# A change to a kernel

A Trainium2 kernel in raw Bass. Each change is traced through the code before it is run; then its result is given, and at the end why.

## The inputs

From the reference program:

~~~python
D_MODEL = 2048
BATCH = 1
SEQ = 256
DEPTH = 1
MIX_WIDTH = D_MODEL
ATTN_HEAD_DIM = 64
ATTN_WIDTH = MIX_WIDTH // 2
ATTN_HEADS = ATTN_WIDTH // ATTN_HEAD_DIM
DILATION_PATTERNS = ((128, 1), (512, 4), (2048, 16))
QBLK = 128
GLA_WIDTH = MIX_WIDTH - ATTN_WIDTH
GLA_HEADS = 4
GLA_KEY_WIDTH = GLA_WIDTH // 2
GLA_HEAD_DK = GLA_KEY_WIDTH // GLA_HEADS
GLA_HEAD_DV = GLA_WIDTH // GLA_HEADS
GLA_GATE_RANK = 16
GLA_GATE_TAU = 16.0
GLA_CHUNK = 64
FFN_HIDDEN = -(-(8 * D_MODEL) // (3 * 256)) * 256
REL_BUCKETS = 32
REL_MAX_DISTANCE = 1024
NORM_EPS = 1e-6
IN_SIZES = (ATTN_WIDTH, ATTN_WIDTH, ATTN_WIDTH,
            GLA_KEY_WIDTH, GLA_KEY_WIDTH, GLA_WIDTH, GLA_WIDTH, 2 * GLA_GATE_RANK)
IN_WIDTH = 3 * ATTN_WIDTH + 2 * GLA_KEY_WIDTH + 2 * GLA_WIDTH + 2 * GLA_GATE_RANK
RET_HEADS = 4
RET_QK_DIM = 64
RET_V_DIM = 128
RET_WIDTH = RET_HEADS * RET_V_DIM
RET_CHUNK = 128
RET_COLS = 2 * RET_HEADS * RET_QK_DIM + 2 * RET_WIDTH
RWKV_HEADS = 8
RWKV_A_RANK = 96
def setup_inputs(seed=0):
    out = dict(first_inputs(seed))
    for name, value in second_inputs(seed + 1).items():
        if name != "x":
            out[name + "_2"] = value
    return out
def setup_inputs(seed=0):
    import zlib
    import numpy as np
    out = dict(_drawn_inputs(seed))
    spreads = {}
    factors = {'attn_norm_w': 2.85,
     'gla_gate_b_fwd': 4.306,
     'gla_gate_b_bwd': 4.354,
     'gla_norm_w': 6.629,
     'ffn_norm_w': 3.98,
     'rwkv_w_up_2': 64.0,
     'rwkv_a0_2': 8.0,
     'rwkv_k_k_2': 200.0,
     'rwkv_k_a_2': 8.0,
     'rwkv_ln_w_2': 64.0,
     'rwkv_ln_b_2': 200.0,
     'ffn_conv_b_2': 31.779,
     'norm_mix_2': 4.142,
     'norm_ffn_2': 12.69}
    for name, (base, spread) in spreads.items():
        noise = np.random.default_rng([zlib.crc32(name.encode()), seed]).standard_normal(out[name].shape)
        drawn = base * np.exp(spread * noise) if base else spread * noise
        out[name] = __import__('jax').numpy.asarray(drawn.astype(out[name].dtype))
    for name, factor in factors.items():
        out[name] = (out[name] * factor).astype(out[name].dtype)
    return out
~~~

## The kernel

This version passes the check below. Parts that the changes do not touch are left out, as marked.

~~~python
from contextlib import ExitStack
import math
import numpy as np
import concourse.bass as bass
from concourse import mybir
ALU = mybir.AluOpType
ACT = mybir.ActivationFunctionType
AX = mybir.AxisListType.X
F32 = mybir.dt.float32
R32 = mybir.dt.float32r
ds = bass.ds
P = 128
S = 256
ST = S // P
D = 2048
# ... lines 16 to 23 left out
GRANK = 16
# ... lines 25 to 35 left out
CH = 64
NCH = S // CH
LOADS = 4
UK, UN = 4, 512
# ... lines 40 to 97 left out
class Kit:
    def __init__(self, nc, ctx, ins, at):
        self.nc, self.ins, self.at = nc, ins, at
# ... lines 101 to 120 left out
        self.stat = sb("stat", [P, 64])
        self.modT = sb("modT", [P, 2 * KT])
        self.modcols = sb("modcols", [P, 6 * D // P])
        self.ps = ctx.enter_context(nc.psum_tensor("ps", [P, 8, 512], F32))
        self.weights_in = [self.sem(f"weights_in{i}") for i in range(LOADS)]
        self.w_hi, self.w_lo, self.a_hi, self.a_lo = (
            self.sem(n) for n in ("weights_hi", "weights_lo", "act_hi", "act_lo"))
        self.ada_w = [self.sem("ada_w0"), self.sem("ada_w1")]
        self.ada_acc, self.ada_sum, self.ada_out = (self.sem("ada_" + n) for n in ("acc", "sum", "out"))
        self.weights_used = self.sem("weights_used")
        self.pair_free = [self.sem(f"pair_free{i}") for i in range(2)]
        self.dve_order = self.sem("dve_order")
        self.act_order = self.sem("act_order")
        self.loaded = self.sem("loaded")
        self.x_added, self.added = self.sem("x_added"), 0
        self.down_sums, self.down_out = self.sem("down_sums"), 0
# ... lines 137 to 175 left out
    def cols(self, name, k):
        return self.col[:, COLS[name] + k:COLS[name] + k + 1]
    def dve(self, ins):
        self.dve_steps += 1
        ins.then_inc(self.dve_order, 1)
        self.nc.vector.wait_ge(self.dve_order, self.dve_steps)
# ... lines 182 to 185 left out
def flat(ap):
    return ap.rearrange("p a b -> p (a b)")
def load(kit, sp, l, i, src, split=None):
    if l >= LOADS:
        sp.wait_ge(kit.w_lo, (2 * (l - LOADS) + 2 if split is None else split) + 16 * i)
# ... lines 191 to 201 left out
def split_hi(kit, act, n, i, m=None):
    m = n if m is None else m
    act.wait_ge(kit.weights_in[(m // 2) % LOADS], 16 * (m // (2 * LOADS) + 1) + 32 * i)
    if n >= SPLITS:
        act.wait_ge(kit.weights_used, n - SPLITS + 1 + 16 * i)
    raw = raw_half(kit, m)
    kit.nc.scalar.activation(kit.slots(n, i)[0], raw, ACT.Copy).then_inc(kit.w_hi, 1)
def split_lo(kit, dve, n, i, m=None):
    dve.wait_ge(kit.w_hi, n + 1 + 16 * i)
    raw = raw_half(kit, n if m is None else m)
    hi, lo = kit.slots(n, i)
    kit.nc.vector.tensor_tensor(lo, raw, hi.bitcast(F32), ALU.subtract).then_inc(kit.w_lo, 1)
def multiply_block(kit, pe, x, form, j, n0, i, use, mid=None):
# ... lines 215 to 218 left out
    for u in range(8):
        n = n0 + u
        w_hi, w_lo = kit.slots(n, i)
        pe.wait_ge(kit.w_lo, n + 1 + 16 * i)
        for kk in range(2):
            k = 2 * u + kk
            a = kk * UN
            for m in range(3):
                for q in ((0, 1) if form == "rows" else (0, 2, 1, 3)):
# ... lines 228 to 240 left out
                    ins = nc.tensor.matmul(out, lhsT=lhsT, rhs=rhs, start=start and m == 0,
                                           stop=(k == KT - 1 and m == 2), skip_group_check=True)
        ins.then_inc(kit.weights_used, 1)
        if mid and u == 0:
            mid()
def run_turns(eng, start, turns, body):
# ... lines 247 to 249 left out
    elif turns - start == 1:
        body(start)
def bring_root(kit, col=33):
    kit.nc.scalar.activation(kit.stat[:, col:col + 1], kit.c("ones")[:, 0:1], ACT.Sqrt)
def rms_root(kit, act, r):
    act.wait_ge(kit.n_mean, r + 1)
    kit.nc.scalar.activation(kit.stat[:, 19:20], kit.stat[:, 19:20], ACT.Sqrt).then_inc(kit.n_rms, 1)
class Final:
    def __init__(self, kit, weight, down, wide, out):
# ... lines 259 to 264 stand in the diff
                                       ).then_inc(self.s_final, 1)
    def weighted(self, dve, t, n):
        dve.wait_ge(self.kit.x_added, self.down.added + n + 1)
        self.kit.nc.vector.tensor_tensor(self.wide[t][:, :], self.kit.x[:, t, 0:2 * UN], self.weight[:, 0:2 * UN], ALU.mult
                                         ).then_inc(self.s_wide, 1)
    def recip(self, dve, t):
        kit, stat = self.kit, self.kit.stat
        dve.wait_ge(kit.n_rms, 2 + t)
        kit.nc.vector.reciprocal(stat[:, 20 + t:21 + t], stat[:, 18 + t:19 + t]).then_inc(kit.s_recip, 1)
        dve.wait_ge(kit.s_recip, 3 + t)
    def added(self, dve, n):
        kit, nc, stat = self.kit, self.kit.nc, self.kit.stat
        if n == 0:
            dve.wait_ge(kit.loaded, self.down.loaded)
            self.weighted(dve, 0, n)
        elif n == 2:
            dve.wait_ge(self.down.s_square, 3)
            kit.dve(nc.vector.tensor_reduce(stat[:, 16:17], stat[:, 0:3], AX, ALU.add))
            nc.vector.tensor_scalar(stat[:, 18:19], stat[:, 16:17], 1.0 / D, NORM_EPS, ALU.mult, ALU.add
# ... lines 284 to 303 stand in the diff
        kit.nc.scalar.activation(at, at, ACT.Sqrt).then_inc(kit.n_rms, 1)
    def scale(self, act, t):
        wide = self.wide[t][:, :]
        act.wait_ge(self.kit.s_recip, 3 + t)
        act.wait_ge(self.s_wide, 1 + t)
        self.kit.nc.scalar.activation(wide, wide, ACT.Copy, scale=self.kit.stat[:, 20 + t:21 + t]).then_inc(self.s_finals, 1)
# ... lines 310 to 315 stand in the diff
        x = self.kit.x
        sp.wait_ge(self.s_finals, 1)
# ... lines 318 to 330 stand in the diff
def spread(kit, out, col):
    return kit.nc.tensor.transpose(out, col.broadcast_to([P, P]), kit.c("ident"))
def turn_sums(kit, acc, bank):
    for q in range(8):
        step = kit.nc.tensor.transpose(kit.ps[:, bank + q // 4, (q % 4) * P:(q % 4 + 1) * P], acc[:, q * P:(q + 1) * P],
                                       kit.c("ident"))
    return step
def reduce_sums(kit, a, bank):
    return kit.nc.vector.tensor_reduce(kit.modcols[:, ds(a, 8)], kit.ps[:, bank:bank + 2, :].rearrange(
        "p b (q n) -> p (b q) n", n=P), AX, ALU.add)
def add_bias(kit, a, count):
    b = COLS["b_ada_2"] + a
    cols = kit.modcols[:, a:a + count]
    kit.dve(kit.nc.vector.tensor_tensor(cols, cols, kit.col[:, b:b + count], ALU.add))
class Ada:
    def __init__(self, kit, w, acc, free=None):
        self.kit, self.w, self.acc, self.free = kit, w, acc, free
    def load(self, sp, lead, j, m):
        kit = self.kit
# ... lines 350 to 359 left out
        nc, kit = self.kit.nc, self.kit
# ... lines 361 to 373 left out
    def sums(self, pe, lead, j, bank=6):
        nc, kit = self.kit.nc, self.kit
# ... lines 376 to 382 left out
    def turned(self, pe, lead, j, bank=6):
        kit = self.kit
# ... lines 385 to 388 left out
    def reduced(self, dve, lead, j, bank=6):
        kit = self.kit
        dve.wait_ge(kit.ada_sum, lead + j)
        reduce_sums(kit, 8 * (lead - 1) + 8 * j, bank).then_inc(kit.ada_out, 1)
    def copy(self, dve, lead, j, bank=6):
        kit = self.kit
# ... lines 395 to 407 left out
def multiply_part(kit, pe, part, n, u, x_hi, x_lo, begun=None):
    nc, j = kit.nc, part.j
    w_hi, w_lo = kit.slots(n)
    per = UNIT // part.width
    for step in range(3 * per):
# ... lines 413 to 424 left out
        for q in ((0, 1) if part.form == "rows" else (0, 2, 1, 3)):
# ... lines 426 to 437 left out
            ins = nc.tensor.matmul(out, lhsT=lhsT, rhs=rhs, start=start and m == 0, stop=ends and m == 2,
                                   skip_group_check=True)
    ins.then_inc(kit.weights_used, 1)
def small_vectors(kit):
    ins = kit.ins
# ... lines 443 to 473 left out
class FirstMixer:
# ... lines 475 to 483 left out
        self.kit, self.mem, ins = kit, mem, kit.ins
# ... lines 485 to 509 left out
        for half in range(2):
# ... lines 511 to 525 left out
        kit.units = n
        kit.pairs = counts
# ... lines 528 to 571 left out
        self.R = t("token_scale", 112, [P, S])
        self.sc = t("attn_sc", 105, [P, 3, 4, ST])
        self.last = t("gla_last", 105.25, [P, 2, GH * NCH])
# ... lines 575 to 604 left out
    def sync(self, sp):
        kit, ins, nc = self.kit, self.kit.ins, self.kit.nc
# ... lines 607 to 611 left out
        for c in range(4):
            if c < 2:
                raw = kit.raw[:, c, :].rearrange("p (k n) -> p k n", k=UK)
                for h in range(2):
                    cols = slice(c * UN + h * UN // 2, c * UN + (h + 1) * UN // 2)
# ... lines 617 to 620 left out
            else:
                cols = slice(c * UN, (c + 1) * UN)
# ... lines 623 to 635 left out
        for l in range(4, len(srcs)):
# ... lines 637 to 657 left out
            if l == 52:
                sp.wait_ge(self.s_O, GH)
                for c in range(4):
                    cols = slice(c * UN, (c + 1) * UN)
# ... lines 662 to 668 left out
        kit = self.kit
# ... lines 670 to 672 left out
        elif k in (2, 6, 8, 12):
# ... lines 674 to 683 left out
        kit, nc = self.kit, self.kit.nc
# ... lines 685 to 716 left out
    def turn_pack(self, pe, n):
        kit = self.kit
        if n:
            pe.wait_ge(self.s_col, n)
        _, w, _ = self.packs[n]
# ... lines 722 to 728 left out
        kit, nc, ps = self.kit, self.kit.nc, self.kit.ps
# ... lines 730 to 800 left out
    def logits(self, pe, h):
        kit, nc, ps = self.kit, self.kit.nc, self.kit.ps
# ... lines 803 to 808 left out
        q, k, _ = self.qkv[h // 8]
# ... lines 810 to 817 left out
        kit, nc, ps = self.kit, self.kit.nc, self.kit.ps
# ... lines 819 to 827 left out
        kit, nc, ps = self.kit, self.kit.nc, self.kit.ps
# ... lines 829 to 844 left out
        bank, half = {(0, 0): (5, 0), (1, 1): (5, 1), (1, 0): (6, 0), (0, 1): (6, 1), (0, 2): (4, 0), (1, 2): (7, 0)}[d, n]
# ... lines 846 to 849 left out
        return self.kit.nc.tensor.matmul(self.update(d, n), lhsT=self.krow[pb:pb + CH, d, t, h * GK:(h + 1) * GK],
                                         rhs=self.gv[pb:pb + CH, t, h * GV:(h + 1) * GV], start=True, stop=True)
    def gla_products(self, pe, h):
        kit, nc, ps = self.kit, self.kit.nc, self.kit.ps
# ... lines 854 to 884 left out
        kit, nc, ps = self.kit, self.kit.nc, self.kit.ps
# ... lines 886 to 891 left out
        for both in zip(lower, upper):
# ... lines 893 to 899 left out
        kit = self.kit
# ... lines 901 to 904 left out
        kit, nc = self.kit, self.kit.nc
# ... lines 906 to 920 left out
        kit, nc, ps = self.kit, self.kit.nc, self.kit.ps
        stat = kit.stat
# ... lines 923 to 1033 left out
        kit, nc = self.kit, self.kit.nc
        half = int(p.name[-1]) * UN
# ... lines 1036 to 1050 left out
        kit = self.kit
# ... lines 1052 to 1056 left out
        kit, nc = self.kit, self.kit.nc
# ... lines 1058 to 1072 left out
    def pack_out(self, dve, n):
        _, w, at = self.packs[n]
        dve.wait_ge(self.s_packT, n + 1)
        self.kit.nc.vector.tensor_copy(self.kit.col[:, at:at + w], self.kit.ps[:, 6, 0:w]).then_inc(self.s_col, 1)
    def scaled_out(self, dve, p):
        kit, nc = self.kit, self.kit.nc
# ... lines 1079 to 1085 left out
        R = self.R[:, :].unsqueeze(1).broadcast_to([P, 4, S])
# ... lines 1087 to 1096 left out
        kit, nc = self.kit, self.kit.nc
# ... lines 1098 to 1103 left out
    def vector_side(self, dve, n):
        kit, nc, ps, stat = self.kit, self.kit.nc, self.kit.ps, self.kit.stat
# ... lines 1106 to 1121 left out
        if n == self.STACK + 1:
            lo = slice(2 * 2 * GRANK, P)
# ... lines 1124 to 1176 left out
        for half in range(2):
# ... lines 1178 to 1197 left out
        kit, nc = self.kit, self.kit.nc
# ... lines 1199 to 1201 left out
        kit, nc, ps = self.kit, self.kit.nc, self.kit.ps
# ... lines 1203 to 1214 left out
    def gates(self, dve, n):
        kit, nc = self.kit, self.kit.nc
        A, B, G, last = self.A, self.B, self.G, self.last
# ... lines 1218 to 1257 left out
        kit, nc, ps = self.kit, self.kit.nc, self.kit.ps
# ... lines 1259 to 1274 left out
        kit, nc = self.kit, self.kit.nc
# ... lines 1276 to 1282 left out
        kit, nc = self.kit, self.kit.nc
# ... lines 1284 to 1301 left out
    def glu_hi(self, act, n):
        kit, nc, stat = self.kit, self.kit.nc, self.kit.stat
# ... lines 1304 to 1311 left out
        if off < 2 and 0 <= c < 4:
            for k in range(4 * c + 2 * off, 4 * c + 2 * off + 2):
                act.wait_ge(self.s_g2T, k + 1)
                nc.scalar.activation(self.x_hi2[:, k, :], kit.ps[:, 4 + k % 4, 0:S], ACT.Identity,
                                     scale=kit.cols("ffn_norm_w", k)).then_inc(self.s_g2hi, 1)
# ... lines 1317 to 1319 left out
        if n == self.R2 + 4:
            act.wait_ge(self.s_R, 2)
            nc.scalar.activation(self.R[:, :], kit.ps[:, 7, 0:S], ACT.Copy).then_inc(self.s_Rout, 1)
    def glu_lo(self, dve, n):
        kit, nc, stat = self.kit, self.kit.nc, self.kit.stat
# ... lines 1325 to 1342 left out
class Glu:
    def __init__(self, kit, mixer, ada, act_out, tmp, w_gate, w_up, head_next):
        self.kit, self.mixer, self.ada, self.tmp, self.head_next = kit, mixer, ada, tmp, head_next
        self.w_gate, self.w_up, self.outf = w_gate, w_up, flat(act_out)
        self.first, self.uses, self.lead = kit.units, list(kit.pairs), kit.ada_groups
# ... lines 1348 to 1351 left out
        kit.units = self.first + 16 * self.turns
        kit.pairs = [u + self.turns for u in self.uses]
        self.down = None
# ... lines 1355 to 1363 left out
        kit, first = self.kit, self.first
# ... lines 1365 to 1375 left out
    def tensor(self, pe):
        kit, mixer, first, uses = self.kit, self.mixer, self.first, self.uses
        x = mixer.x_hi2, mixer.x_lo2
        def body(i, j, _, summed):
            mid = (lambda: self.ada.turned(pe, self.lead, j)) if summed else None
            if isinstance(i, int) and i == 0:
                for pair in range(2):
                    part = Part("T", None, 0, pair, 8, ())
                    pe.wait_ge(kit.pair_free[pair], uses[pair] + 1)
                    for u in range(8):
# ... lines 1386 to 1388 left out
                        pe.wait_ge(kit.w_lo, n + 1)
# ... lines 1390 to 1399 left out
        kit, first = self.kit, self.first
# ... lines 1401 to 1411 left out
    def vector(self, dve):
        kit, nc, first, uses = self.kit, self.kit.nc, self.first, self.uses
        R = self.mixer.R[:, :].unsqueeze(1).broadcast_to([P, 4, S])
        by_token = lambda ap: ap.rearrange("p (m s) -> p m s", m=4)
        pair = lambda j: by_token(flat(kit.ps[:, 2 * j:2 * j + 2, :]))
        def body(i, j, half, summed):
            for s in range(16):
# ... lines 1419 to 1426 left out
                if s == 8:
                    if begun:
                        dve.wait_ge(self.mixer.s_Rout, 2)
                    dve.wait_ge(kit.weights_used, first + 8 + 16 * i)
                    nc.vector.tensor_tensor(by_token(self.tmp), pair(0), R, ALU.mult).then_inc(kit.pair_free[0], 1)
            if half is None:
                self.down.first_lo(dve)
            dve.wait_ge(kit.weights_used, first + 16 + 16 * i)
            nc.vector.tensor_tensor(pair(1), pair(1), R, ALU.mult).then_inc(self.s_up, 1)
            dve.wait_ge(self.s_up, 1 + i)
            dve.wait_ge(self.s_silu, 1 + i)
            nc.vector.tensor_tensor(self.outf[:, ds(4 * S * i, 4 * S)], self.tmp, flat(kit.ps[:, 2:4, :]), ALU.mult
                                    ).then_inc(kit.pair_free[1], 1)
        self.in_turns(dve, body)
class Down:
    def __init__(self, kit, w, w_tiles, actT, head_next, final_w, final_src, ring, gate=None, ada=None, accs=(),
                 weighted=None, ext=None):
        self.kit, self.w, self.w_tiles, self.actT, self.head_next = kit, w, w_tiles, actT, head_next
        self.final_w, self.final_src, self.gate, self.ada, self.accs = final_w, final_src, gate, ada, accs
        self.hi, self.lo = ring
# ... lines 1447 to 1455 stand in the diff
            self.s_y = kit.sem("x_weighted")
        self.s_square = kit.sem("square_sums" if weighted else "square_sums_2")
        self.final = self.next = None
        self.ext = ext
        self.lead = kit.ada_groups
        kit.ada_groups += len(accs)
        self.pairs = list(kit.pairs)
        kit.units = self.first + 2 * w_tiles
# ... lines 1464 to 1470 stand in the diff
                body(k, 0)
            return
        lead, turns = self.w_tiles % 8, self.w_tiles // 8
        for k in range(lead):
            body(k, 0)
# ... lines 1476 to 1478 left out
        for k in range(self.w_tiles - 8, self.w_tiles - 4):
            body(k, 0)
    def order(self, p):
        at = 2 * self.w_tiles - 8
        return divmod(p, 2) if p < at else (self.w_tiles - 4 + (p - at) % 4, (p - at) // 4)
    def source(self, p):
        if p >= 2 * self.w_tiles:
            return self.first + p
        k, half = self.order(p)
        return self.first + 2 * k + half
    def tail(self):
        return range(2 * self.w_tiles - 8, 2 * self.w_tiles)
    def sync(self, sp):
        kit, first, w_tiles = self.kit, self.first, self.w_tiles
        sp.wait_ge(kit.ada_sum, self.lead)
        sp.dma_start(self.final_w[:, :], self.final_src).then_inc(kit.loaded, 16)
# ... lines 1495 to 1516 left out
    def tensor(self, pe):
        kit, nc, first, w_tiles = self.kit, self.kit.nc, self.first, self.w_tiles
        R = len(self.hi)
        def unit(p, k, half, i):
            n = first + p
            w_hi, w_lo = kit.slots(n, i)
# ... lines 1523 to 1526 left out
            pe.wait_ge(kit.w_lo, n + 1 + 16 * i)
            for t in ((1, 0) if begun else range(ST)):
# ... lines 1529 to 1531 left out
                for m in range(3):
                    for q in range(2):
                        wh, wl = (x[:, q * UN:(q + 1) * UN] for x in (w_hi, w_lo))
                        lhsT, rhs = ((h, wh), (h, wl), (l, wh))[m]
                        ins = nc.tensor.matmul(kit.ps[:, 4 * t + 2 * half + q, :], lhsT=lhsT, rhs=rhs,
                                               start=(k == 0 and m == 0), stop=ends and m == 2, skip_group_check=True)
            ins.then_inc(kit.weights_used, 1)
# ... lines 1539 to 1542 left out
        tail = self.tail()
        def products(p, t, quarters):
            k, half = self.order(p)
            w_hi, w_lo = self.slot(p)
            h, l = (x[k % R][:, t * P:(t + 1) * P] for x in (self.hi, self.lo))
            for m, (lhsT, w) in enumerate(((h, w_hi), (h, w_lo), (l, w_hi))):
                for q in quarters:
# ... lines 1550 to 1555 stand in the diff
            ins = products(p, 0, range(2))
            if p in (tail[3], tail[7]):
                ins.then_inc(kit.down_sums, 1)
        for p in tail[:4]:
            products(p, 1, range(2)).then_inc(kit.weights_used, 1)
# ... lines 1561 to 1568 stand in the diff
            return tuple(w[:, x, :] for w in self.ext)
        return self.kit.slots(self.first + p)
    def tail_hi(self, act, p):
        kit, n, m = self.kit, self.first + p, self.source(p)
        x = p - (2 * self.w_tiles - 4)
# ... lines 1574 to 1576 left out
        if x == 0:
            act.wait_ge(kit.a_lo, self.k_lo + self.w_tiles)
        act.wait_ge(kit.weights_in[(m // 2) % LOADS], 16 * (m // (2 * LOADS) + 1))
        kit.nc.scalar.activation(self.ext[0][:, x, :], raw_half(kit, m), ACT.Copy).then_inc(kit.w_hi, 1)
    def next_hi(self, act, u):
        kit, n = self.kit, self.first + 2 * self.w_tiles + u
        act.wait_ge(kit.weights_in[(n // 2) % LOADS], 16 * (n // (2 * LOADS) + 1))
        act.wait_ge(kit.weights_used, self.first + 2 * self.w_tiles - 4)
        kit.nc.scalar.activation(kit.slots(n)[0], raw_half(kit, n), ACT.Copy).then_inc(kit.w_hi, 1)
    def tail_lo(self, dve, p):
        kit, n, m = self.kit, self.first + p, self.source(p)
# ... lines 1588 to 1591 left out
        hi, lo = (w[:, x, :] for w in self.ext)
        dve.wait_ge(kit.w_hi, n + 1)
        kit.nc.vector.tensor_tensor(lo, raw_half(kit, m), hi.bitcast(F32), ALU.subtract).then_inc(kit.w_lo, 1)
    def ada_sums(self, pe, a, q0=0, q1=8):
        kit = self.kit
# ... lines 1597 to 1604 left out
        kit, count, a = self.kit, len(self.accs), 8 * self.lead
# ... lines 1606 to 1611 left out
    def first_hi(self, act):
        for k in range(4):
            self.kit.nc.scalar.activation(self.hi[k], self.act_tile(k, 0), ACT.Copy).then_inc(self.kit.a_hi, 1)
# ... lines 1615 to 1617 left out
    def lo_tile(self, dve, k, i):
        kit, R = self.kit, len(self.hi)
# ... lines 1620 to 1624 left out
    def scalar(self, act):
        kit, nc, first, w_tiles = self.kit, self.kit.nc, self.first, self.w_tiles
        R = len(self.hi)
        def tile(k, i):
            if k >= 4:
                act.wait_ge(kit.weights_used, first + max(0, 2 * (k - R) + 2) + 16 * i)
            nc.scalar.activation(self.hi[k % R], self.act_tile(k, i), ACT.Copy).then_inc(kit.a_hi, 1)
# ... lines 1632 to 1650 left out
    def squares(self, act, n):
        kit, nc, at = self.kit, self.kit.nc, n
        a, b, t = self.ENDS[n]
        act.wait_ge(kit.x_added, self.added + n + 1)
        nc.scalar.activation(self.sums_of(n), kit.x[:, t, a:b], ACT.Square, accum_out=kit.stat[:, at:at + 1]
                             ).then_inc(self.s_square, 1)
        if self.weighted:
            y, junk = self.weighted
            act.wait_ge(self.s_y, n + 1)
            nc.scalar.activation(junk[:, t, a:b], y[:, t, a:b], ACT.Square, accum_out=kit.stat[:, 6 + at:7 + at]
                                 ).then_inc(self.s_square, 1)
    def vector(self, dve):
        kit, nc, first, w_tiles = self.kit, self.kit.nc, self.first, self.w_tiles
# ... lines 1664 to 1667 left out
        def unit(p, i, tail=False):
            if tail:
# ... lines 1670 to 1672 left out
            if steps:
                units = 2 * w_tiles - 15
# ... lines 1675 to 1677 left out
        def body(k, i):
            for p in (2 * k, 2 * k + 1):
                unit(p, i)
            self.lo_tile(dve, k + 4, i)
        self.in_turns(dve, body)
        for p in self.tail():
            if p + AHEAD < 2 * w_tiles:
                unit(p, 0, True)
        for n in range(len(self.ENDS)):
            self.add(dve, n)
            if n == 4 and not self.last:
                split_lo(kit, dve, first + 2 * w_tiles, 0)
            if self.final:
                self.final.added(dve, n)
            elif n == 2:
                self.next.recip_early(dve)
    def add(self, dve, n):
        kit, nc = self.kit, self.kit.nc
# ... lines 1696 to 1705 stand in the diff
        nc.vector.tensor_tensor(x, sums, x, ALU.add).then_inc(kit.x_added, 1)
        if self.weighted:
            dve.wait_ge(kit.loaded, self.loaded)
            dve.wait_ge(kit.x_added, self.added + n + 1)
            nc.vector.tensor_tensor(self.weighted[0][:, t, a:b], x, self.final_w[:, a:b], ALU.mult
                                    ).then_inc(self.s_y, 1)
class Turned:
    PIECES = (0, UN // 2), (UN // 2, UN), (UN, 2 * UN), (2 * UN, 3 * UN), (3 * UN, 4 * UN)
    def __init__(self, kit, rows, scaled, r, x_hi, x_lo, tmp, mod):
        self.kit, self.rows, self.scaled, self.r = kit, rows, scaled, r
        self.x_hi, self.x_lo, self.tmp, self.mod = x_hi, x_lo, tmp, mod
        self.before, self.pieces = KT * kit.turned, len(self.PIECES) * kit.turned
# ... lines 1718 to 1726 left out
        self.kit.nc.scalar.activation(out, src, ACT.Copy, scale=r).then_inc(self.kit.s_scaled[0], 1)
    def scale_early(self, act):
        kit = self.kit
# ... lines 1730 to 1737 left out
        kit = self.kit
        for n, (a, _) in enumerate(self.PIECES):
# ... lines 1740 to 1749 left out
        kit = self.kit
        pe.wait_ge(kit.s_scaled[0], self.pieces + 2)
        kit.nc.tensor.transpose(kit.ps[:, 4 + k, 0:P], self.scaled[0][:, 0, k * P:(k + 1) * P], kit.c("ident"))
    def hi(self, act, k):
        kit, nc, m = self.kit, self.kit.nc, self.mod
# ... lines 1755 to 1760 left out
    def lo(self, dve, k):
        kit, nc, m = self.kit, self.kit.nc, self.mod
# ... lines 1763 to 1771 left out
def wait_parts(kit, pe, turned, n, kk, m):
    if m == 0:
        pe.wait_ge(kit.s_xhi, turned.before + kk + 1)
        pe.wait_ge(kit.w_hi, n + 1)
    elif m == 1:
        pe.wait_ge(kit.s_xlo, turned.before + kk + 1)
    else:
        pe.wait_ge(kit.w_lo, n + 1)
def multiply_tiles(kit, pe, part, n, u, x_hi, x_lo, begun=None):
    nc, j = kit.nc, part.j
    w_hi, w_lo = kit.slots(n)
    spans = part.spans or [(q * P, (q + 1) * P) for q in range(4)]
    for step in range(6):
# ... lines 1785 to 1790 left out
        for q in ((0, 1) if part.form == "rows" else (0, 2, 1, 3)):
# ... lines 1792 to 1803 left out
            ins = nc.tensor.matmul(out, lhsT=lhsT, rhs=rhs, start=start and m == 0, stop=ends and m == 2,
                                   skip_group_check=True)
    ins.then_inc(kit.weights_used, 1)
class SecondMixer:
# ... lines 1808 to 1814 left out
    def __init__(self, kit, base, y, down):
        self.kit, ins = kit, kit.ins
        self.down, self.weighted, self.squares_in = down, down.s_y, down.s_square
# ... lines 1818 to 1832 left out
        for half in range(2):
# ... lines 1834 to 1836 left out
        for half, groups in enumerate(((2, 0), (3, 1))):
# ... lines 1838 to 1842 left out
        self.first = kit.units
# ... lines 1844 to 1852 left out
        kit.units = self.first + n
        kit.pairs = counts
# ... lines 1855 to 1860 left out
        (self.s_ups, self.s_mix, self.s_code, self.s_z, self.s_sw, self.s_sa, self.s_gate, self.s_gout,
         self.s_t1, self.s_G, self.s_Gm, self.s_eG, self.s_eGm) = (
            sem(n) for n in ("ups_in", "unmixed", "codes", "low_products", "decay_gate", "a_gate", "gate",
# ... lines 1864 to 1895 left out
        scaled = [t(f"m2_scaled{c}", 68 + 4 * c, [P, ST, UN]) for c in range(4)]
# ... lines 1897 to 1906 left out
        self.v, self.gate, self.bonus = t("rw_v", 80, T4), t("rw_gate", 84, T4), t("rw_bonus", 88, T4)
# ... lines 1908 to 1944 left out
        for half, at in enumerate(self.MOBA):
# ... lines 1946 to 1958 left out
    def sync(self, sp):
        kit, ins, nc = self.kit, self.kit.ins, self.kit.nc
# ... lines 1961 to 1968 left out
        for l in range(4, len(srcs)):
# ... lines 1970 to 1995 left out
            if l == 54:
                sp.wait_ge(self.s_rwout, 1)
                for c in range(4):
                    cols = slice(c * UN, (c + 1) * UN)
# ... lines 2000 to 2006 left out
    def tensor(self, pe):
        kit, nc = self.kit, self.kit.nc
# ... lines 2009 to 2017 left out
        for p in self.parts:
# ... lines 2019 to 2021 left out
            for u in range(p.units):
# ... lines 2023 to 2037 left out
                hi, lo = zip(*(self.unit_operand(p, u, kk) for kk in range(2)))
# ... lines 2039 to 2043 left out
        for u in range(p.units):
            hi, lo = zip(*(self.unit_operand(p, u, kk) for kk in range(2)))
            self.last_units(p, u, hi, lo, 1)
    def last_units(self, p, u, hi, lo, t):
        kit = self.kit
        w_hi, w_lo = kit.slots(self.first + p.start + u)
# ... lines 2050 to 2060 left out
    def unit_operand(self, p, u, kk):
        k = 2 * u + kk
        if p.name.startswith("out0"):
            hi, lo = self.mout[k] if k < 4 else (self.ohi[:, k - 4, :], self.olo[:, k - 4, :])
        elif p.name.startswith("out1"):
            hi, lo = self.mout[4 + k] if k < 4 else (self.yhi[:, k - 4, :], self.ylo[:, k - 4, :])
        else:
            hi, lo = self.x_hi[:, k, :], self.x_lo[:, k, :]
# ... lines 2069 to 2086 left out
        kit, stat = self.kit, self.headstat[:, 1, :]
# ... lines 2088 to 2096 left out
        kit, nc, ps = self.kit, self.kit.nc, self.kit.ps
# ... lines 2098 to 2202 left out
        kit, nc, ps = self.kit, self.kit.nc, self.kit.ps
# ... lines 2204 to 2217 left out
    def products(self, pe, kind):
        kit, nc, ps = self.kit, self.kit.nc, self.kit.ps
        lhs, rhs = ((self.bet, self.kap), (self.kap, self.bet), (self.kt, self.kap), (self.bet, self.rt),
                    (self.kt, self.rt))[kind]
        if kind < 2:
            pe.wait_ge(self.s_rows, 6 + 2 * kind)
        elif kind == 2:
            pe.wait_ge(self.s_ev, 2)
        elif kind == 4:
            pe.wait_ge(self.s_ev, 3)
        base = (6, 4)[kind % 2]
        for t in range(ST):
            for m in range(4):
                o = t * 4 * CH + m * CH
                for par in range(2):
                    hb = RWN * par
                    for c, rows in enumerate(self.CHUNKS):
                        a = t * P + c * CH
                        ins = nc.tensor.matmul(ps[self.x_rows(c, par, t) if kind == 1 else rows, base + par, o:o + CH],
                                               lhsT=lhs[hb:hb + RWN, m, a:a + CH], rhs=rhs[hb:hb + RWN, m, a:a + CH],
                                               start=True, stop=True)
        ins.then_inc(self.s_pr, 1)
# ... lines 2240 to 2251 left out
        kit, nc, ps = self.kit, self.kit.nc, self.kit.ps
# ... lines 2253 to 2263 left out
        bank, a = ((4, 0), (5, 0), (5, 0), (5, 4 * CH))[2 * g + t]
# ... lines 2265 to 2271 left out
        bank, a = ((6, 0), (7, 0), (7, 0), (7, 2 * CH))[2 * g + t]
# ... lines 2273 to 2295 left out
        both = behind is not None and behind < 8
# ... lines 2297 to 2327 left out
        kit, nc, ps = self.kit, self.kit.nc, self.kit.ps
# ... lines 2329 to 2346 left out
        kit, nc, ps = self.kit, self.kit.nc, self.kit.ps
# ... lines 2348 to 2369 left out
        kit, nc, ps = self.kit, self.kit.nc, self.kit.ps
# ... lines 2371 to 2755 left out
    def added_out(self, dve, p):
# ... lines 2757 to 2761 left out
        sums = kit.ps[:, 2 * p.j:2 * p.j + 2, :]
# ... lines 2763 to 2766 left out
    def added_last(self, dve, t):
# ... lines 2768 to 2773 left out
        sums, x = kit.ps[:, 2 * p.j + t, :], kit.x[:, t, p.col:p.col + UN]
# ... lines 2775 to 2839 left out
    def rwkv_solve(self, dve, n):
# ... lines 2841 to 2843 left out
        products = lambda bank: flat(ps[:, bank:bank + 2, :]).rearrange("p (k c) -> p k c", c=CH)
        X, XT = every(self.X[:, :, :, :]), every(self.XT[:, :, :, :])
# ... lines 2846 to 2866 left out
        if step is not None:
# ... lines 2868 to 2871 left out
            if step < 8 and g == 0:
                for t in range(ST):
                    X = self.block_half(self.X[:, 0, t, :], step, 0)
                    nc.vector.tensor_tensor(X, X, blocks(ps[:, 6 + t, 0:2 * CH]), ALU.subtract)
            elif step < 8:
                X = self.block_half(whole(self.X), step, 0)
# ... lines 2878 to 2993 left out
    def moba(self, dve, n):
# ... lines 2995 to 3021 left out
        if h is not None:
            dve.wait_ge(self.s_mhi, h + 1)
            hi, lo = self.mout[h]
# ... lines 3025 to 3029 left out
class ConvGlu:
    BEGUN, GROUP = 6, 38
    def __init__(self, kit, base, mixer, w, head_next):
# ... lines 3033 to 3037 left out
        scaled = [t(f"conv_scaled{c}", at, [P, ST, UN]) for c, at in enumerate((60, 32, 36, 92))]
# ... lines 3039 to 3127 left out
    def scalar(self, act):
# ... lines 3129 to 3135 left out
        def body(i):
            for j in range(2):
                for u in range(8):
# ... lines 3139 to 3145 left out
                    if (j, u) == (1, 3):
                        act.wait_ge(kit.pair_free[0], uses[0] + 2 + i)
                        nc.scalar.activation(flat(y[:, 0, :, :]), flat(y[:, 0, :, :]), ACT.Silu).then_inc(self.s_silu, 1)
# ... lines 3149 to 3151 left out
                act.wait_ge(kit.weights_used, first + 8 * (j + 1) + 16 * i)
# ... lines 3153 to 3224 left out
def program(nc, ins, at, out):
    with ExitStack() as ctx:
# ... lines 3227 to 3252 left out
        lo = [t(f"down_lo{n}", a, [P, S], R32)[:, :] for n, a in enumerate((104, 105, 110, 111))]
        down = Down(kit, ins["w_down"][0], F1 // P, actT, second_head, fin, ins["final_norm_w"].partition_broadcast(P),
                    (tiles("down_hi", 44) + [first.x_hi2[:, k, :] for k in range(8)],
                     lo + [first.x_lo2[:, k, :] for k in range(8)]), ada=ada, accs=accs,
                    weighted=(y, junk), ext=spare("down", 0))
        glu.down = down
        with nc.Block() as block:
            @block.gpsimd
            def _(pool):
                pool.wait_ge(kit.weights_used, down.first)
                pool.wait_ge(kit.w_hi, down.first + AHEAD)
                pool.wait_ge(kit.pair_free[1], down.pairs[1] + 1)
                pool.wait_ge(kit.loaded, 16)
                kit.clear_sems()
            second = SecondMixer(kit, base, y, down)
            conv = ConvGlu(kit, base, second, ins["w_ffn_up_2"][0], wide_head(ins["w_ffn_down_2"][0]))
            fin2 = t("final_w2", 60, [P, D])
            down2 = Down(kit, ins["w_ffn_down_2"][0], F2 // P, conv.actT, None, fin2,
                         ins["norm_final_2"].partition_broadcast(P),
                         (tiles("down2_hi", 88) + ring(conv.x_hi), tiles("down2_lo", 68) + ring(conv.x_lo)),
                         conv.gate, ext=spare("down2", 20))
            conv.down, down.next, second.next = down2, second, conv
            final = Final(kit, fin2, down2, [t(f"final_wide{n}", 8 + 4 * n, [P, 2 * UN]) for n in range(ST)], out)
            down2.final = final
            @block.sync
            def _(sp):
                first.sync(sp)
                glu.sync(sp)
                down.sync(sp)
                kit.wait_cleared(sp)
                second.sync(sp)
                conv.sync(sp)
                down2.sync(sp)
                final.sync(sp)
            @block.tensor
            def _(pe):
                first.tensor(pe)
                glu.tensor(pe)
                down.tensor(pe)
                kit.wait_cleared(pe)
                second.tensor(pe)
                conv.tensor(pe)
                down2.tensor(pe)
            @block.scalar
            def _(act):
                first.scalar(act)
                glu.scalar(act)
                down.scalar(act)
                kit.wait_cleared(act)
                second.scalar(act)
                conv.scalar(act)
                down2.scalar(act)
                final.scalar(act)
            @block.vector
            def _(dve):
                first.vector(dve)
                glu.vector(dve)
                down.vector(dve)
                kit.wait_cleared(dve)
                second.vector(dve)
                conv.vector(dve)
                down2.vector(dve)
                final.vector(dve)
# ... lines 3316 to 3333 left out
~~~

## The check

Each version is built for the chip and then run in the instruction-level simulator with its race detector on. The run must end, and the outputs must be finite and agree with the reference within bounds. A version can fail by a data race, a semaphore race, a deadlock, NaN or inf, wrong values, a read of memory that it has not written, or a refusal by the build. The simulator fills memory that was never written with NaN and refuses most reads of bytes that still belong to an earlier tile.

## Change 1, to the kernel above

~~~diff
--- before.py
+++ after.py
@@ -259,6 +259,7 @@
         self.kit, self.weight, self.down, self.wide, self.out = kit, weight, down, wide, out
         self.s_wide, self.s_final, self.s_finals = kit.sem("final_weighted"), kit.sem("final_rows"), kit.sem("final_wide")
         self.s_stored = kit.sem("stored")
+    LAST = (2 * UN, 2 * UN + UN // 2), (2 * UN + UN // 2, 3 * UN + UN // 2), (3 * UN + UN // 2, 4 * UN)
     def scaled(self, dve, t, a, b):
         nc, x = self.kit.nc, self.kit.x[:, t, a:b]
         nc.vector.scalar_tensor_tensor(x, x, self.kit.stat[:, 20 + t:21 + t], self.weight[:, a:b], ALU.mult, ALU.mult
@@ -284,20 +285,20 @@
                                     ).then_inc(kit.n_mean, 1)
             self.recip(dve, 0)
             self.scaled(dve, 0, 2 * UN, 4 * UN)
-        elif n == 4:
+        elif n == 5:
             self.weighted(dve, 1, 3)
-        elif n == 5:
-            dve.wait_ge(self.down.s_square, 5)
-            kit.dve(nc.vector.tensor_reduce(stat[:, 17:18], stat[:, 3:5], AX, ALU.add))
+        elif n == 6:
+            dve.wait_ge(self.down.s_square, 6)
+            kit.dve(nc.vector.tensor_reduce(stat[:, 17:18], stat[:, 3:6], AX, ALU.add))
             kit.dve(nc.vector.tensor_scalar(stat[:, 17:18], stat[:, 17:18], 1.0 / D, NORM_EPS, ALU.mult, ALU.add))
     def vector(self, dve):
         kit, nc, stat = self.kit, self.kit.nc, self.kit.stat
-        dve.wait_ge(self.down.s_square, 6)
-        nc.vector.scalar_tensor_tensor(stat[:, 19:20], stat[:, 5:6], 1.0 / D, stat[:, 17:18], ALU.mult, ALU.add
+        dve.wait_ge(self.down.s_square, 7)
+        nc.vector.scalar_tensor_tensor(stat[:, 19:20], stat[:, 6:7], 1.0 / D, stat[:, 17:18], ALU.mult, ALU.add
                                        ).then_inc(kit.n_mean, 1)
         self.recip(dve, 1)
-        for q in (2, 3):
-            self.scaled(dve, 1, q * UN, (q + 1) * UN)
+        for a, b in self.LAST:
+            self.scaled(dve, 1, a, b)
     def root(self, act, t):
         kit, at = self.kit, self.kit.stat[:, 18 + t:19 + t]
         act.wait_ge(kit.n_mean, 2 + t)
@@ -310,6 +311,8 @@
     def scalar(self, act):
         self.root(act, 1)
         self.scale(act, 1)
+        act.wait_ge(self.s_finals, 2)
+        self.store(act, 1, 0, 2 * UN, self.wide[1][:, :])
     def store(self, sp, t, a, b, src):
         sp.dma_start(self.out[0, t * P:(t + 1) * P, a:b], src).then_inc(self.s_stored, 16)
     def sync(self, sp):
@@ -318,13 +321,10 @@
         self.store(sp, 0, 0, 2 * UN, self.wide[0][:, :])
         sp.wait_ge(self.s_final, 1)
         self.store(sp, 0, 2 * UN, 4 * UN, x[:, 0, 2 * UN:4 * UN])
-        sp.wait_ge(self.s_final, 2)
-        self.store(sp, 1, 2 * UN, 3 * UN, x[:, 1, 2 * UN:3 * UN])
-        sp.wait_ge(self.s_finals, 2)
-        self.store(sp, 1, 0, 2 * UN, self.wide[1][:, :])
-        sp.wait_ge(self.s_final, 3)
-        self.store(sp, 1, 3 * UN, 4 * UN, x[:, 1, 3 * UN:4 * UN])
-        sp.wait_ge(self.s_stored, 16 * 5)
+        for n, (a, b) in enumerate(self.LAST):
+            sp.wait_ge(self.s_final, 2 + n)
+            self.store(sp, 1, a, b, x[:, 1, a:b])
+        sp.wait_ge(self.s_stored, 16 * 6)
 def keep_busy(kit, count, bank=7, col=0):
     for _ in range(count):
         kit.nc.tensor.transpose(kit.ps[:, bank, col:col + P], kit.c("ident"), kit.c("ident"))
@@ -1447,9 +1447,11 @@
         self.first, self.k_lo = kit.units, kit.act_splits
         kit.act_splits += w_tiles
         self.last = head_next is None
+        if self.last:
+            self.ENDS = self.ENDS[:5] + ((3 * UN, 3 * UN + UN // 2, 1), (3 * UN + UN // 2, 4 * UN, 1))
         self.added, self.out = kit.added, kit.down_out
         kit.added += len(self.ENDS)
-        kit.down_out += 3
+        kit.down_out += 4 if self.last else 3
         self.loaded = kit.loads(1)
         self.weighted = weighted
         if weighted:
@@ -1464,7 +1466,7 @@
     ENDS = tuple((a, b, t) for t in range(ST) for a, b in ((0, 2 * UN), (2 * UN, 3 * UN), (3 * UN, 4 * UN)))
     def sums_of(self, n):
         a, b, t = self.ENDS[n]
-        return flat(self.kit.ps[:, 4 * t + a // UN:4 * t + b // UN, :])
+        return flat(self.kit.ps[:, 4 * t:4 * t + 4, :])[:, a:b]
     def in_turns(self, eng, body):
         if self.accs:
             for k in range(self.w_tiles - 4):
@@ -1550,6 +1552,15 @@
                     ins = nc.tensor.matmul(kit.ps[:, 4 * t + 2 * half + q, :], lhsT=lhsT, rhs=w[:, q * UN:(q + 1) * UN],
                                            start=False, stop=k == w_tiles - 1 and m == 2, skip_group_check=True)
             return ins
+        def halves(p, c):
+            k, half = self.order(p)
+            w_hi, w_lo = self.slot(p)
+            cols = slice(UN + c * UN // 2, UN + (c + 1) * UN // 2)
+            h, l = (x[k % R][:, P:2 * P] for x in (self.hi, self.lo))
+            for m, (lhsT, w) in enumerate(((h, w_hi), (h, w_lo), (l, w_hi))):
+                ins = nc.tensor.matmul(kit.ps[:, 4 + 2 * half + 1, c * UN // 2:(c + 1) * UN // 2], lhsT=lhsT, rhs=w[:, cols],
+                                       start=False, stop=k == w_tiles - 1 and m == 2, skip_group_check=True)
+            return ins
         for p in tail:
             pe.wait_ge(kit.a_lo, self.k_lo + self.order(p)[0] + 1)
             pe.wait_ge(kit.w_lo, first + p + 1)
@@ -1561,8 +1572,15 @@
         for p in tail[4:]:
             ins = products(p, 1, (0,))
         ins.then_inc(kit.down_sums, 1)
-        for p in tail[4:]:
-            products(p, 1, (1,)).then_inc(kit.weights_used, 1)
+        if self.last:
+            for p in tail[4:]:
+                ins = halves(p, 0)
+            ins.then_inc(kit.down_sums, 1)
+            for p in tail[4:]:
+                halves(p, 1).then_inc(kit.weights_used, 1)
+        else:
+            for p in tail[4:]:
+                products(p, 1, (1,)).then_inc(kit.weights_used, 1)
     def slot(self, p):
         x = p - (2 * self.w_tiles - 4)
         if x >= 0:
@@ -1696,10 +1714,10 @@
         a, b, t = self.ENDS[n]
         if n == 3:
             dve.wait_ge(kit.weights_used, self.first + 2 * self.w_tiles - 4)
-        elif n == 5:
+        elif n == len(self.ENDS) - 1:
             dve.wait_ge(kit.weights_used, self.first + 2 * self.w_tiles)
         else:
-            dve.wait_ge(kit.down_sums, self.out + (1, 2, 2, 0, 3)[n])
+            dve.wait_ge(kit.down_sums, self.out + (1, 2, 2, 0, 3, 4)[n])
         sums, x = self.sums_of(n), kit.x[:, t, a:b]
         if self.gate is not None:
             kit.dve(nc.vector.tensor_tensor(sums, sums, self.gate[:, a:b], ALU.mult))
~~~

### Trace

1. Hunks in order.
 - `Final.LAST`: three column spans of row tile 1, (1024,1280), (1280,1792), (1792,2048).
 - `Final.added` and `vector`: the n cases move to 5 and 6, the `s_square` thresholds become 6 and 7, and stat columns 3 to 6 are used.
 - `Final.scalar`: the Scalar queue now stores the wide half of tile 1.
 - `Final.sync`: three stores by `LAST`, and the total becomes `16 * 6`.
 - `Down.__init__`: for the last Down, `ENDS` gets seven pieces, the final two being (1536,1792,1) and (1792,2048,1). `down_out` moves by 4.
 - `sums_of`: slices four flattened banks.
 - `halves`: matmuls of 256 columns into one bank.
 - Tail loop: the last Down runs `halves(p, 0)`, increments `down_sums`, then runs `halves(p, 1)`.
 - `add`: the final index is `len(self.ENDS) - 1`, and the tuple gets a sixth entry, 4.

2. Do the piece indices agree? With seven pieces, n=0,1,2 cover t=0, and n=3,4,5,6 cover t=1 as (0,1024), (1024,1536), (1536,1792), (1792,2048). The override is set on the instance before `kit.added += len(self.ENDS)`, so `kit.added` grows by 7. The loop in `vector` uses `range(len(self.ENDS))`, so it runs seven times. The Scalar loop that calls `squares` is in lines left out, so its trip count cannot be confirmed here.

3. Do the statistics columns collide? `squares` writes `kit.stat[:, at:at + 1]` with at=n, so columns 0 to 6. Column 6 is otherwise written at `kit.stat[:, 6 + at:7 + at]`, under `if self.weighted`, and down2 passes no `weighted`. Tile 1 sums columns 3:6 after `s_square` reaches 6, then adds column 6 after 7. All four pieces are counted once, and nothing is read early.

4. Do the `down_sums` values line up? With `self.out` as base, `tail[3]` gives +1, `tail[7]` +2, the last `products(p, 1, (0,))` +3, and the last `halves(p, 0)` +4. `add` waits 1, 2, 2 for n=0..2, `weights_used` for n=3, 3 for n=4, 4 for n=5, and `weights_used` at `first + 2 * w_tiles` for n=6. The tail still gives eight `weights_used` increments, four from `tail[:4]` and four from `halves(p, 1)`. No wait is unreachable, so there is no deadlock here.

5. Are the products complete? For `tail[4:]`, half is 1. `products(p, 1, (0,))` fills bank 4+2+0 = 6. `halves(p, c)` writes `kit.ps[:, 4 + 2 * half + 1, ...]`, which is bank 7, columns 0:256 for c=0 and 256:512 for c=1. The weight columns are 512:768 and 768:1024, the same halves. `start=False` keeps the accumulation, and both halves run all three m terms over four tiles. The sums are arithmetically right.

6. Which banks does the Vector queue touch while TensorE is still writing? Before the change, n=4 handled bank 6 after +3 while TensorE filled bank 7, and n=5 waited for every tail product. Now n=5 handles columns 1536:1792 of tile 1. `flat(self.kit.ps[:, 4 * t:4 * t + 4, :])[:, a:b]` with t=1 begins at bank 4, and 1536/512 = 3, so it lies in bank 7, columns 0:256.

7. What is TensorE doing then? The increment to 4 sits on the last `halves(p, 0)` matmul. Directly behind it come `for p in tail[4:]: halves(p, 1).then_inc(kit.weights_used, 1)`: four calls of three matmuls each, twelve in all, into bank 7 columns 256:512, all 128 partitions. No wait stands between them.
 The Vector queue leaves `wait_ge(kit.down_sums, self.out + 4)`. As down2 is built with `conv.gate`, it runs `tensor_tensor(sums, sums, self.gate[:, a:b], ALU.mult)`, which reads and writes bank 7, then `nc.vector.tensor_tensor(x, sums, x, ALU.add)`, which reads bank 7 again. Nothing orders these with the twelve matmuls.

8. Does disjointness of columns save it? The Trainium skill's PSUM page says two engines must not access one bank in one 32-partition quadrant at the same time, disjoint columns included. The hardware does not stall: it raises a collision error, and colliding reads or writes go wrong. Both sides cover all four quadrants, so the suspicion stands.

9. Could the Vector queue be late enough to miss the overlap? At n=5 it may still be finishing n=4, whose wait is +3, but no semaphore makes it wait for `halves(p, 1)`. That wait, `weights_used` at `first + 2 * w_tiles`, belongs only to n=6. Timing alone would separate them, and the twelve matmuls start right at the signal.

10. Is there a second pair? `squares(5)` waits `x_added >= added + 6`, then ScalarE writes `self.sums_of(5)`, bank 7 columns 0:256. The Vector queue, after `weighted(dve, 1, 3)`, goes to `add` n=6, which reads and writes bank 7 columns 256:512 once `weights_used` is complete. No wait in `add` concerns `s_square`; the wait for `s_square` 6 comes after `add(6)`, in `Final.added`. ScalarE against VectorE in bank 7 is therefore unordered as well. Since `squares(5)` can also run while `halves(p, 1)` continues, ScalarE can meet TensorE there too.

11. The stores. Two for tile 0, three of `LAST` and one from the Scalar queue make six, so `16 * 6` is exact. `s_final` goes 1, then 2 to 4, matching `2 + n`. The Scalar store waits `s_finals` 2, which `scale(act, 1)` raises on completion. The `LAST` spans tile 1024:2048 with no gap. `add(6)` is visible to `scaled` through `x_added`, `squares(6)` and `s_square` 7. These close.

12. Are the new operands legal? A 256-column slice in one bank is a legal matmul output, and `sums_of` for n=5 starts on a 4-byte boundary. Each vector instruction has one PSUM input. The build has nothing new to refuse in the printed lines.

13. Forecast. Counts, stat columns and stores hold. The fault met first is bank 7: VectorE's gate and add of piece 5 run unordered beside TensorE's `halves(p, 1)`, followed by ScalarE's square write beside VectorE's piece 6. The byte ranges are disjoint, so only a check by bank reports it, which leaves some room for a pass. A PSUM bank conflict counts as a data race here, and that is the expected failure.

Verdict before the run: it fails with a data race (chance of passing: 22 in 100).

### Result

The version failed with a data race.

~~~text
PsumBankConflict: PSUM bank conflict (core 0): DVE READ(ps) and the earlier PE WRITE(ps) both use PSUM bank 7, partitions 0-31, and nothing orders them: the earlier instruction is PE instruction #16801 and engine DVE is only synchronized with PE instructions through #16789.
Prior Instruction I-15553 :  PE Matmult out=[dt.float32@ps_set+3840:[[4096, 128], [1, 256]]] in=[dt.float32r@down2_last_hi_229_set+3840:[[4096, 128], [1, 256]], dt.float32r@down2_lo3_228_set+128:[[256, 128], [1, 128]]] start_tensor_calc=False stop_tensor_calc=True tile_size=(128, 128) tile_position=(0, 0)  update:S[weights_used]++1
Current Instruction I-22295 : DVE TensorTensor wait:S[down_sums]>=7 out=[dt.float32@ps_set+3584:[[4096, 128], [1, 256]]] in=[dt.float32@ps_set+3584:[[4096, 128], [1, 256]], dt.float32@gate2_row_210_set+1536:[[2048, 128], [1, 256]]] op=AluOpType.mult  update:S[dve_order]++1
~~~

## Trying a fix

Steps 6, 7 and 10 found this: I-22295, released at `down_sums` 7, gates bank 7 while PE #16801, I-15553, writes columns 256:512. A repair must keep the second half's matmuls and `squares(5)` out of bank 7; drained bank 0 and bank 6 can take them.

~~~diff
--- before.py
+++ after.py
@@ -1559,6 +1559,7 @@
             h, l = (x[k % R][:, P:2 * P] for x in (self.hi, self.lo))
             for m, (lhsT, w) in enumerate(((h, w_hi), (h, w_lo), (l, w_hi))):
-                ins = nc.tensor.matmul(kit.ps[:, 4 + 2 * half + 1, c * UN // 2:(c + 1) * UN // 2], lhsT=lhsT, rhs=w[:, cols],
-                                       start=False, stop=k == w_tiles - 1 and m == 2, skip_group_check=True)
+                ins = nc.tensor.matmul(kit.ps[:, 7 * (1 - c), c * UN // 2:(c + 1) * UN // 2], lhsT=lhsT, rhs=w[:, cols],
+                                       start=c == 1 and p == tail[4] and m == 0, stop=k == w_tiles - 1 and m == 2,
+                                       skip_group_check=True)
             return ins
         for p in tail:
@@ -1577,4 +1578,5 @@
                 ins = halves(p, 0)
             ins.then_inc(kit.down_sums, 1)
+            pe.wait_ge(self.s_square, 1)
             for p in tail[4:]:
                 halves(p, 1).then_inc(kit.weights_used, 1)
@@ -1671,5 +1673,9 @@
         a, b, t = self.ENDS[n]
         act.wait_ge(kit.x_added, self.added + n + 1)
-        nc.scalar.activation(self.sums_of(n), kit.x[:, t, a:b], ACT.Square, accum_out=kit.stat[:, at:at + 1]
+        sums = self.sums_of(n)
+        if self.last and n == 5:
+            act.wait_ge(self.s_square, 5)
+            sums = self.sums_of(4)[:, 0:UN // 2]
+        nc.scalar.activation(sums, kit.x[:, t, a:b], ACT.Square, accum_out=kit.stat[:, at:at + 1]
                              ).then_inc(self.s_square, 1)
         if self.weighted:
@@ -1715,9 +1721,14 @@
         if n == 3:
             dve.wait_ge(kit.weights_used, self.first + 2 * self.w_tiles - 4)
-        elif n == len(self.ENDS) - 1:
+        elif n == 5 and not self.last:
             dve.wait_ge(kit.weights_used, self.first + 2 * self.w_tiles)
         else:
-            dve.wait_ge(kit.down_sums, self.out + (1, 2, 2, 0, 3, 4)[n])
+            dve.wait_ge(kit.down_sums, self.out + (1, 2, 2, 0, 3, 4, 4)[n])
         sums, x = self.sums_of(n), kit.x[:, t, a:b]
+        if n == 6:
+            kit.dve(nc.vector.tensor_tensor(sums, sums, self.gate[:, a:b], ALU.mult))
+            kit.dve(nc.vector.tensor_tensor(x, sums, x, ALU.add))
+            dve.wait_ge(kit.weights_used, self.first + 2 * self.w_tiles)
+            sums = kit.ps[:, 0, UN // 2:UN]
         if self.gate is not None:
             kit.dve(nc.vector.tensor_tensor(sums, sums, self.gate[:, a:b], ALU.mult))
~~~

TensorE fills bank 0 after `squares(0)` while VectorE works in bank 7, and `squares(5)` writes bank 6, so no two engines share a bank unordered. Piece 6 gains gate times the partial sum plus gate times the remainder. New risks are the start flag in bank 0, the read of bank 7 columns whose own group had no stop, and the left-out Scalar loop, likely seven turns. The ordering argument outweighs them. Chance of passing: 77 in 100.

The patched version passed the check.

The run confirms that the seven-piece tail passes with the second half in bank 0 and the square of piece 5 in bank 6; the patched version was not run on a chip. It cures the fault and keeps TensorE's overlap with piece 5, at the cost of two more VectorE instructions and two waits on `s_square`. Neither bank move, and neither wait, was tested alone. "A repair must keep" is too strong: waits on `weights_used` before piece 5 and on `s_square` before piece 6 would also give an order. The pair in the message was found by steps 6 to 8; step 10 found other pairs in bank 7. The forecast's seven turns guess at left-out lines.

## Why change 1 failed

Two engines in one PSUM bank and the same partitions need an order. The Trainium skill's PSUM page states it per bank and 32-partition quadrant, disjoint columns included. It reports the hardware error as measured, so on a chip the run could also end with that error and wrong data if the two accesses meet in time (not run).

Before the change the last two pieces were whole banks, 6 and 7, and bank 7's reader waited for every product.

The trace in hindsight. Steps 6 to 8 decided it, and they hold: piece 5 lies in bank 7, the twelve `halves(p, 1)` matmuls follow with no wait, and disjoint columns do not help. Step 2 left the trip count of `squares` open; the passing run fits seven turns, since `Final.vector` waits for `s_square` 7, but those lines stay unprinted. Step 10's second pair, ScalarE's square of piece 5 beside VectorE's piece 6, was not reported in the failing run; the patched version removes it by moving that square to bank 6.

To carry over. When a PSUM result is split so that one engine uses one part while another engine may still use the next, check that the parts lie in different banks or different 32-partition quadrants; different columns of one bank in the same quadrant need an order between the two accesses.
